# A change to a kernel

A Trainium2 kernel in raw Bass. Each change is traced through the code before it is run; then its result is given, and at the end why.

## The inputs

From the reference program:

~~~python
D_MODEL = 1024
BATCH = 1
SEQ = 512
DEPTH = 2
N_A_LAYERS = DEPTH // 2
N_B_LAYERS = DEPTH - N_A_LAYERS
HEAD_DIM = 64
SB_HEADS = D_MODEL // HEAD_DIM
NSA_HEADS = D_MODEL // HEAD_DIM
NSA_KV_GROUPS = 4
NSA_HPG = NSA_HEADS // NSA_KV_GROUPS
CMP_LEN = 32
CMP_STRIDE = 16
CMP_HIDDEN = 256
SEL_LEN = 64
SEL_TOPK = 16
WINDOW = 512
D_FF = 4 * D_MODEL
ROPE_THETA = 500000.0
ROT_DIM = HEAD_DIM // 4
Q_BLOCK = 128
NORM_EPS = 1e-5
NEG = -1e30
FORCED_SCORE = 1e6
DEPTH_2 = 1
MIX_WIDTH = D_MODEL
SWA_Q_HEADS = 8
SWA_KV_HEADS = 2
SWA_GROUP = SWA_Q_HEADS // SWA_KV_HEADS
WINDOW_2 = 128
BLOCK = 128
DIFF_HEADS = 4
DIFF_VDIM = 2 * HEAD_DIM
SWA_Q_COLS = SWA_Q_HEADS * HEAD_DIM
SWA_KV_COLS = SWA_KV_HEADS * HEAD_DIM
DIFF_QK_COLS = DIFF_HEADS * 2 * HEAD_DIM
DIFF_V_COLS = DIFF_HEADS * DIFF_VDIM
IN_COLS = SWA_Q_COLS + 2 * SWA_KV_COLS + 2 * DIFF_QK_COLS + DIFF_V_COLS
SWA_OUT = SWA_Q_HEADS * HEAD_DIM
DIFF_OUT = DIFF_HEADS * DIFF_VDIM
MEM_LEN = 256
CROSS_HEADS = 4
def setup_inputs(seed=0):
    out = dict(first_inputs(seed))
    for name, value in second_inputs(seed + 1).items():
        if name != "x":
            out[name + "_2"] = value
    return out
def setup_inputs(seed=0):
    import zlib
    import numpy as np
    out = dict(_drawn_inputs(seed))
    spreads = {}
    factors = {'kv_norm': 8.0,
     'nsa_gate_b': 4.53,
     'g_mix_2': 4.641,
     'sinks_2': 8.0,
     'lambda_q1_2': 6.379,
     'lambda_k1_2': 4.569,
     'lambda_k2_2': 4.039,
     'g_diff_2': 5.433,
     'g_cross_2': 8.0,
     'g_mem_2': 8.0,
     'g_mlp_2': 10.011,
     'g_final_2': 8.33}
    for name, (base, spread) in spreads.items():
        noise = np.random.default_rng([zlib.crc32(name.encode()), seed]).standard_normal(out[name].shape)
        drawn = base * np.exp(spread * noise) if base else spread * noise
        out[name] = __import__('jax').numpy.asarray(drawn.astype(out[name].dtype))
    for name, factor in factors.items():
        out[name] = (out[name] * factor).astype(out[name].dtype)
    return out
~~~

## The kernel

This version passes the check below. Parts that the changes do not touch are left out, as marked.

~~~python
import concourse.bass as bass
from concourse import mybir
from concourse.alu_op_type import AluOpType as ALU
from contextlib import ExitStack
import numpy as np
F32 = mybir.dt.float32
F32R = mybir.dt.float32r
I32 = mybir.dt.int32
ACT = mybir.ActivationFunctionType
AXL = mybir.AxisListType
P = 128
S = 512
D = 1024
KT = D // P
QT = S // P
MEM = 256
HD = 64
BLK = 256
# ... lines 19 to 41 left out
def build_program(nc, dram, out):
    b = FIRST
    with ExitStack() as ctx:
        base = [(nc.sbuf_base + 63) // 64 * 64]
        def place(name, shape, dt=F32, at=None):
            size = 4 * int(np.prod(shape[1:]))
            size = (size + 31) // 32 * 32
            if at is None:
                at = base[0]
                base[0] += size
            return nc.alloc_sbuf_tensor_at(name, shape, dt, offset=at)
        def sem(name):
            return ctx.enter_context(nc.semaphore(name))
        KB = 1024
        x = place("x_res", [P, KT, S])
        HOFF = base[0]
        h_hi = place("h_hi", [P, KT, S], F32R)
        h_lo = place("h_lo", [P, KT, S], F32R)
        w_raw = place("w_raw", [P, 2, KT, BLK])
        w_hi = place("w_hi", [P, 2, KT, BLK], F32R)
        w_lo = place("w_lo", [P, 2, KT, BLK], F32R)
# ... lines 63 to 65 left out
        AOFF = base[0]
# ... lines 67 to 69 left out
        rstd = place("rstd", [P, S])
        XOFF = base[0]
# ... lines 72 to 100 left out
        rcol = place("rcol", [P, QT])
# ... lines 102 to 114 left out
        v_early = place("v_early", [P, QT, P], at=OOFF + 26 * KB)
        tok_raw = place("tok_raw", [P, 4, 4, BLK], at=AOFF)
        tok_lo = place("tok_lo", [P, 4, 4, BLK], F32R, at=AOFF)
        tok_hi = place("tok_hi", [P, 4, 4, BLK], F32R, at=AOFF + 16 * KB)
        sum_raw = place("sum_raw", [P, 4, 4, P], at=AOFF + 32 * KB)
# ... lines 120 to 125 stand in the diff
        k_slc = place("k_slc", [P, 4, S], at=AOFF + 32 * KB)
        k_win = place("k_win", [P, 4, S], at=AOFF + 40 * KB)
        q_plain = place("q_plain", [P, KT, S], at=AOFF)
        q_rot = place("q_rot", [P, KT, S], at=AOFF + 16 * KB)
        n_probs = place("n_probs", [P, 4, 2, 5 * P], at=HOFF)
# ... lines 131 to 133 left out
        cpre, cwork, cexpb = (place("c" + n, [P, 2 * BLK], at=OOFF + 2 * i * KB) for i, n in enumerate(("pre", "work", "expb")))
# ... lines 135 to 143 left out
        vd = place("vd", [P, QT, 512], at=AOFF + 28 * KB)
# ... lines 145 to 156 left out
        c_v = place("c_v", [P, 2, D], at=AOFF + 24 * KB)
        mem = place("mem_in", [P, KT, MEM], at=AOFF + 32 * KB)
        m_lo = place("m_lo", [P, KT, MEM], F32R, at=AOFF + 4 * KB)
        m_hi = place("m_hi", [P, KT, MEM], F32R, at=AOFF + 40 * KB)
# ... lines 161 to 165 left out
        ps = ctx.enter_context(nc.psum_tensor("ps", [P, 8, S], F32))
        flat = ps[:, :, :].rearrange("p a b -> p (a b)")
        raw_landed = [sem("raw_landed0"), sem("raw_landed1")]
        hi_ready, split_ready = sem("hi_ready"), sem("split_ready")
        tile_done, tile_free = sem("tile_done"), sem("tile_free")
# ... lines 171 to 175 left out
        sq_ready, acc_ready, sum_done = sem("sq_ready"), sem("acc_ready"), sem("sum_done")
# ... lines 177 to 205 left out
        def wait(eng, s, value):
            if not isinstance(value, int) or value > 0:
                eng.wait_ge(s, value)
        def f32(ap):
            return ap.bitcast(F32)
        def span(start, n):
            return bass.ds(start, n) if not isinstance(start, int) else slice(start, start + n)
        def norm(first, splits, squares, parts):
            return dict(first=first, splits=splits, squares=squares, parts=parts)
        sq, acc, acc2 = nrm[:, 0, :], nrm[:, 1, :], rstd[:, :]
        g_of = lambda name: gain[:, GAINS.index(name), :]
        x_split = lambda g: (x, S, g, h_hi, h_lo)
        NORMS = dict(
            mix0=norm(None, [x_split(g_of("mix0"))], [(x, S, None, acc)], "T"),
# ... lines 220 to 222 left out
            mix2=norm(b["in"] - 4, [x_split(gain12)], [(x, S, None, acc), (x, S, g_of("final1"), acc2)], "double"),
# ... lines 224 to 227 left out
        counts = [0, 0, 0]
        for i, k in enumerate(NORMS.values()):
            k.update(i=i, h0=counts[0], s0=counts[1], a0=counts[2])
            counts[0] += KT * len(k["splits"])
# ... lines 232 to 239 stand in the diff
                act.wait_ge(x_landed[t // 2], 16)
            elif final is not None:
                act.wait_ge(*final)
            else:
                act.wait_ge(tile_free, 4 + 2 * k["first"] + t + 1)
            for src, n, g, hi, lo in k["splits"] if splits else []:
# ... lines 246 to 255 stand in the diff
            m = len(k["splits"])
            for p, (src, n, g, hi, lo) in enumerate(k["splits"] if splits else []):
                dve.wait_ge(hhi_ready, k["h0"] + m * t + p + 1)
                dve.scalar_tensor_tensor(out=lo[:, t, 0:n], in0=src[:, t, :], scalar=g[:, t:t + 1], in1=f32(hi[:, t, 0:n]),
                                         op0=ALU.mult, op1=ALU.subtract).then_inc(h_ready, 1)
            m = len(k["squares"])
            for p, (src, n, g, into) in enumerate(k["squares"] if squares else []):
# ... lines 263 to 270 stand in the diff
            for t in range(first, first + n):
                act.wait_ge(mem_landed, 16)
                act.activation(m_hi[:, t, :], mem[:, t, :], ACT.Copy, scale=g_of("mem")[:, t:t + 1]).then_inc(mem_hi, 1)
                wait(act, mem_added, t - 1)
                act.activation((macc if t == 0 else msq)[:, :], mem[:, t, :], ACT.Square).then_inc(mem_squared, 1)
        def vector_memory(dve, first, n):
            for t in range(first, first + n):
                dve.wait_ge(mem_hi, t + 1)
                dve.scalar_tensor_tensor(out=m_lo[:, t, :], in0=mem[:, t, :], scalar=g_of("mem")[:, t:t + 1], in1=f32(m_hi[:, t, :]),
                                         op0=ALU.mult, op1=ALU.subtract).then_inc(mem_split, 1)
                dve.wait_ge(mem_squared, t + 1)
                if t > 0:
                    wait(dve, mem_added, t - 1)
                    dve.tensor_tensor(macc[:, :], macc[:, :], msq[:, :], ALU.add).then_inc(mem_added, 1)
        MEMORY_TILES = {0: (0, 2), 1: (2, 3), 2: (5, 3)}
        def tensor_root(pe, name):
# ... lines 287 to 293 left out
            else:
                pe.wait_ge(acc_ready, k["a1"])
# ... lines 296 to 306 left out
        def scalar_root(act, name):
# ... lines 308 to 314 left out
            if k["parts"] == "double":
                root(sq, ps[:, 4, :])
                root(rcol[:, :], ps[:, 6, 0:QT], 1)
                root(rstd[:, :], ps[:, 5, :], 1).then_inc(std_ready, 1)
                return
            if k["parts"] == "memory":
                root(mrstd[:, :], ps[:, 5, 0:MEM])
                root(rcol[:, 0:2], ps[:, 6, 0:2]).then_inc(std_ready, 1)
# ... lines 323 to 325 left out
            root(rstd[:, :], ps[:, 4, :]).then_inc(std_ready, 1)
# ... lines 327 to 338 left out
        def vector_final1(first, n):
            def run(dve):
                if first == 0:
                    dve.reciprocal(sq, sq).then_inc(final1_ready, 1)
# ... lines 343 to 348 left out
        def tensor_final(pe):
            k = NORMS["final2"]
            wait(pe, std_ready, k["i"])
            pe.wait_ge(acc_ready, k["a1"])
# ... lines 353 to 364 left out
        def scalar_final(act):
            act.wait_ge(sum_done, NORMS["final2"]["i"] + 1)
            act.activation(rcol[:, :], ps[:, 6, 0:QT], ACT.Sqrt, bias=eps_c[:, 0:1], scale=1.0 / D).then_inc(std_ready, 1)
            act.wait_ge(spread, 2)
            act.activation(rstd[:, :], ps[:, 5, :], ACT.Copy).then_inc(rstd_copied, 1)
        def vector_final(dve):
            dve.wait_ge(std_ready, NORMS["final2"]["i"] + 1)
            dve.reciprocal(rcol[:, :], rcol[:, :]).then_inc(rstd_ready, 1)
            dve.wait_ge(rstd_ready, NORMS["final2"]["i"] + 1)
            for half in (0, 1):
                dve.tensor_tensor(diag[:, 2 * half:2 * half + 2, :], ident[:, :].unsqueeze(1).broadcast_to([P, 2, P]),
                                  rcol[:, 2 * half:2 * half + 2].unsqueeze(2).broadcast_to([P, 2, P]), ALU.mult).then_inc(diag_ready, 1)
# ... lines 377 to 381 left out
        def pool_final(pool):
# ... lines 383 to 387 left out
            for t in POOL_TILES:
                pool.tensor_tensor(x[:, t, :], x[:, t, :], rstd[:, :], ALU.mult).then_inc(xp_ready, 1)
# ... lines 390 to 393 left out
        def scalar_resplit(act):
            act.wait_ge(tile_done, 2 * b["cmp"])
            for t in range(KT):
                act.activation(h_hi[:, t, :], x[:, t, :], ACT.Copy, scale=g_of("mix1")[:, t:t + 1]).then_inc(rhi_ready, 1)
        def vector_resplit(dve):
            for t in range(KT):
                dve.wait_ge(rhi_ready, t + 1)
                dve.scalar_tensor_tensor(out=h_lo[:, t, :], in0=x[:, t, :], scalar=g_of("mix1")[:, t:t + 1],
                                         in1=f32(h_hi[:, t, :]), op0=ALU.mult, op1=ALU.subtract).then_inc(r_ready, 1)
# ... lines 403 to 414 left out
        def scalar_split(act, blk, par, half):
            act.wait_ge(raw_landed[par], 16 * half + 16)
            wait(act, tile_done, 2 * blk - 2)
            act.activation(w_hi[:, par, :, :], w_raw[:, par, :, :], ACT.Copy).then_inc(hi_ready, 1)
        def vector_split(dve, blk, par):
            dve.wait_ge(hi_ready, blk + 1)
            dve.tensor_tensor(w_lo[:, par, :, :], w_raw[:, par, :, :], f32(w_hi[:, par, :, :]), ALU.subtract).then_inc(split_ready, 1)
        def next_split(eng, which, first, i, u):
            nxt = first + u + 1
            if isinstance(i, int) and nxt + 2 * i >= NBLK:
                return
            if which == "scalar":
                scalar_split(eng, nxt + 2 * i, nxt % 2, nxt // 2 + i)
            else:
                vector_split(eng, nxt + 2 * i, nxt % 2)
        def three(pe, o, l_hi, l_lo, r_hi, r_lo, first, last):
            pe.matmul(o, l_hi, r_hi, start=first, stop=False)
            pe.matmul(o, l_hi, r_lo, start=False, stop=False)
            return pe.matmul(o, l_lo, r_hi, start=False, stop=last)
# ... lines 434 to 441 left out
                    scalar_tile(act, "mix0", t, squares=False)
                if c > 0:
                    for t in (2 * c - 2, 2 * c - 1):
                        scalar_tile(act, "mix0", t, splits=False)
        def vector_first(dve):
            for c in range(4):
                dve.wait_ge(*((wf_hi, c + 1) if c < 3 else (hi_ready, 1)))
                dve.tensor_tensor(w_lo[:, 0, part_of_first(c), :], w_raw[:, 0, part_of_first(c), :],
                                  f32(w_hi[:, 0, part_of_first(c), :]), ALU.subtract).then_inc(wf_lo if c < 3 else split_ready, 1)
                for t in (2 * c, 2 * c + 1):
                    vector_tile(dve, "mix0", t, squares=False)
                if c > 0:
                    for t in (2 * c - 2, 2 * c - 1):
                        vector_tile(dve, "mix0", t, splits=False)
        def tensor_first(pe):
            pe.wait_ge(tile_free, 2)
            for k in range(KT):
                if k % 2 == 0:
                    pe.wait_ge(*((wf_lo, k // 2 + 1) if k < 6 else (split_ready, 1)))
                pe.wait_ge(h_ready, k + 1)
                for j in (0, 1):
                    w = slice(j * P, j * P + P)
                    mm = three(pe, ps[:, j, :], w_hi[:, 0, k, w], w_lo[:, 0, k, w], h_hi[:, k, :], h_lo[:, k, :], k == 0, k == KT - 1)
                    if k == KT - 1:
                        mm.then_inc(tile_done, 1)
        def tensor_block_T(pe, blk, par, r_hi, r_lo, n, ready=None, tiles=(0, 1), root=None, order=tuple(range(KT)), last=None, inner=None):
            pe.wait_ge(split_ready, blk + 1)
            for j in tiles:
# ... lines 470 to 480 left out
                mm.then_inc(tile_done, 1)
                if root is not None and j == (NORMS[root]["parts"] == "double"):
                    tensor_root(pe, root)
        def tensor_block_N(pe, blk, par, plan, inner=None):
            a_hi, a_lo = (m_hi, m_lo) if plan is MEMORY else (h_hi, h_lo)
            pe.wait_ge(split_ready, blk + 1)
            for j, parts in plan:
                if inner is not None and j == 1:
                    inner()
                pe.wait_ge(tile_free, 2 * blk + j + 1)
                for tt, c0, cn, at in parts:
                    for k in range(KT):
                        mm = three(pe, ps[:, 2 * par + j, at:at + cn], a_hi[:, k, tt * P:tt * P + P],
# ... lines 494 to 499 stand in the diff
            return (h_ready, NORMS[name]["h0"] + split, len(NORMS[name]["splits"]))
        def run_between(eng, between, i, u):
            if between is not None and isinstance(i, int) and 2 * i + u in between:
                between[2 * i + u](eng)
# ... lines 504 to 511 left out
        def tensor_linear_N(pe, first, n, plan, between=None):
            def step(i, u):
                tensor_block_N(pe, first + 2 * i + u, (first + u) % 2, plan)
                run_between(pe, between, i, u)
            block_steps(pe, n, step)
# ... lines 517 to 523 left out
        def vector_linear(dve, first, n, evacuate, root=None, between=None):
            def step(i, u):
                next_split(dve, "vector", first, i, u)
                if root is not None and isinstance(i, int) and i + u == 0:
                    vector_root(dve, root)
                for j in (0, 1):
                    dve.wait_ge(tile_done, 2 * (first + 2 * i + u) + j + 1)
                    evacuate(i, u, j, 2 * ((first + u) % 2) + j).then_inc(tile_free, 1)
                run_between(dve, between, i, u)
            block_steps(dve, n, step, ahead=max(between) // 2 + 1 if between else 1 if root else 0)
# ... lines 534 to 541 left out
        def vector_residual(dve, name):
            first = NORMS[name]["first"]
            for q in range(4):
                next_split(dve, "vector", first, 0, q)
                for j in (0, 1):
                    t = 2 * q + j
                    dve.wait_ge(tile_done, 2 * first + t + 1)
                    dve.tensor_tensor(x[:, t, :], ps[:, 2 * ((first + q) % 2) + j, :], x[:, t, :], ALU.add).then_inc(tile_free, 1)
# ... lines 550 to 554 left out
        def to_N(dve, dst):
            def evacuate(i, u, j, bank):
                return dve.tensor_tensor(dst[:, 2 * j:2 * j + 2, span(BLK * (2 * i + u), BLK)],
                                         ps[:, bank, :].rearrange("p (a b) -> p a b", a=2),
                                         rcol[:, 2 * j:2 * j + 2].unsqueeze(2).broadcast_to([P, 2, BLK]), ALU.mult)
            return evacuate
        SLOTS = 32
# ... lines 562 to 575 left out
        def late_bank(first, t):
            slot, tiles = (SLOTS - 3, (4, 5, 6, 0)) if t in (4, 5, 6, 0) else (SLOTS - 2, (1, 2, 3, 7))
# ... lines 578 to 586 left out
        def tensor_mlp(pe, m, name):
# ... lines 588 to 594 left out
            def seven_products(slot):
                blk = first + slot
                par = blk % 2
# ... lines 598 to 610 left out
                pe.wait_ge(split_ready, blk + 1)
# ... lines 612 to 614 left out
                product(low + 1, 0, sums(3), tokens(1, 1)).then_inc(tile_done, 2)
            def output(slot):
                blk, v = first + slot, OUTPUT[slot]
                par, c = blk % 2, v // 2
# ... lines 619 to 621 left out
                pe.wait_ge(split_ready, blk + 1)
                for i in range(4):
# ... lines 624 to 629 left out
                    if i % 2:
                        mm.then_inc(tile_done, 1)
            def late_output(slot):
                blk = first + slot
                par = blk % 2
                w = lambda side, k, i: side[:, par, :, :].rearrange("p a b -> p (a b)")[:, S * k + P * i:S * k + P * i + P]
                pe.wait_ge(split_ready, blk + 1)
                pe.wait_ge(tile_free, 2 * blk + 2)
                for i, (t, c) in enumerate(LATE[slot]):
# ... lines 639 to 643 left out
                    if c == 7 and t in (0, 4, 7):
                        mm.then_inc(tile_done, 2)
# ... lines 646 to 658 left out
        def scalar_mlp(act, m, name, following):
            first = b["mlp%d" % m]
            def hidden(slot):
# ... lines 662 to 667 left out
                act.activation(hid_buf[:, :, :], hid_buf[:, :, :], ACT.Square).then_inc(hid_y, 1)
# ... lines 669 to 671 left out
            def plain_quarters(slot):
                blk = first + slot
                par = blk % 2
                act.wait_ge(raw_landed[par], 16 * (blk // 2) + 16)
                act.wait_ge(tile_done, 2 * blk - 2)
                act.activation(w_hi[:, par, 4:8, :], w_raw[:, par, 4:8, :], ACT.Copy).then_inc(plain_high, 1)
                act.activation(quarter(0, 0, w_hi[:, par, :, :]), quarter(0, 0, w_raw[:, par, :, :]), ACT.Copy).then_inc(plain_high, 1)
# ... lines 679 to 684 left out
            def copy_product(slot):
                n = SEVENS * m + HIDDEN[slot] - PLAIN
                act.wait_ge(product_done, n + 1)
                act.activation(first_product[:, :], ps[:, extra_bank(slot) + 1, 0:BLK], ACT.Copy).then_inc(product_copied, 1)
# ... lines 689 to 719 left out
        def vector_mlp(dve, m, name, following):
            first = b["mlp%d" % m]
            def sums_and_lows(slot):
                blk = first + slot
                par = blk % 2
                n = SEVENS * m + HIDDEN[slot] - PLAIN
                raw, hi, lo = (w[:, par, :, :] for w in (w_raw, w_hi, w_lo))
                dve.wait_ge(raw_landed[par], 16 * (blk // 2) + 16)
                dve.wait_ge(tile_done, 2 * blk - 2)
                dve.tensor_tensor(sum_raw[:, 0, :, :], quarter(1, 0, raw), quarter(1, 1, raw), ALU.add).then_inc(sums_made, 1)
# ... lines 730 to 742 left out
                dve.tensor_tensor(sum_lo[:, 3, :, :], sum_raw[:, 3, :, :], f32(sum_hi[:, 3, :, :]), ALU.subtract).then_inc(split_ready, 1)
            def add_products(slot):
# ... lines 745 to 748 left out
                two = lambda bank: ps[:, bank, :].rearrange("p (a b) -> p a b", a=2)
# ... lines 750 to 752 left out
                dve.wait_ge(tile_done, 2 * blk + 2)
                dve.tensor_tensor(q[:, 0:2, :], two(low), twice(first_product[:, :]), ALU.add).then_inc(product_added, 1)
                dve.wait_ge(product_added, 3 * n + 1)
                dve.tensor_tensor(q[:, 2, :], ps[:, c, BLK:2 * BLK], q[:, 1, :], ALU.add).then_inc(product_added, 1)
                dve.wait_ge(product_added, 3 * n + 2)
                dve.tensor_tensor(q[:, 1:4:2, :], twice(ps[:, c, 0:BLK]), q[:, 1:3, :], ALU.add).then_inc(product_added, 1)
                dve.wait_ge(product_added, 3 * n + 3)
                dve.tensor_tensor(q[:, 1:3, :], two(low + 1), q[:, 1:3, :], ALU.add).then_inc(tile_free, 2)
# ... lines 761 to 764 left out
            def plain_hidden(slot):
                blk = first + slot
                wait(dve, hid_ready, 16 * m + HIDDEN[slot])
                for j in (0, 1):
                    dve.wait_ge(tile_done, 2 * blk + j + 1)
# ... lines 770 to 776 left out
            def output(slot):
                blk, v = first + slot, OUTPUT[slot]
                for i in (0, 2):
                    t, bank = 4 * (v % 2) + i, output_bank(blk, slot, i)
                    dve.wait_ge(tile_done, 2 * blk + i // 2 + 1)
                    dve.tensor_tensor(x[:, t:t + 2, :], ps[:, bank:bank + 2, :], x[:, t:t + 2, :], ALU.add).then_inc(tile_free, 1)
            def late_output(t):
                dve.wait_ge(*late_done_at(m, t))
                dve.tensor_tensor(x[:, t, :], ps[:, late_bank(first, t), :], x[:, t, :],
                                  ALU.add).then_inc(late_free_at(m, t)[0], 2 if t in (0, 4, 7) else 1)
            g = NORMS[name]["splits"][0][2]
            x_part = lambda k, side: x[:, k, BLK * side:BLK * side + BLK]
            def token_difference():
                dve.wait_ge(acc_ready, NORMS[name]["a1"])
                dve.tensor_tensor(tok_raw[:, 0, :, :], x[:, 0:4, BLK:2 * BLK], x[:, 0:4, 0:BLK], ALU.subtract).then_inc(tok_made, 1)
            def token_sums():
                dve.wait_ge(tok_gained, m + 1)
                for i, (k0, side, take) in ((2, (4, 1, 0)), (1, (0, 0, 2)), (3, (4, 0, 2))):
                    if i == 1:
                        dve.wait_ge(tok_made, 4 * m + 2)
                    for k in range(4):
                        ins = dve.scalar_tensor_tensor(out=tok_raw[:, i, k, :], in0=x_part(k0 + k, side), scalar=g[:, k0 + k:k0 + k + 1],
# ... lines 799 to 802 left out
                    dve.wait_ge(tok_high, 2 * m + n + 1)
                    dve.tensor_tensor(tok_lo[:, i:i + 2, :, :], tok_raw[:, i:i + 2, :, :], f32(tok_hi[:, i:i + 2, :, :]),
                                      ALU.subtract).then_inc(tok_ready, 1)
            for slot in range(SLOTS):
                blk = first + slot
# ... lines 808 to 813 stand in the diff
                    vector_split(dve, blk + 1, (blk + 1) % 2)
                if slot == 0:
                    vector_root(dve, name)
                    token_difference()
                if slot - 1 in HIDDEN:
# ... lines 819 to 822 left out
                    tokens_low()
                if seven(slot):
                    add_products(slot)
                elif slot in HIDDEN:
                    plain_hidden(slot)
# ... lines 828 to 837 stand in the diff
        BLOCKS = (((0, 0), (0, 3), (1, 3), (2, 3), (3, 3)), ((0, 1), (0, 2), (1, 1), (1, 2), (2, 2)))
        def segment(k, i):
            t = TILES[k % 2][i]
            at = P * (TILES[k % 2][0] + 1) if i else 0
            return t, at, P * (t + 1)
# ... lines 843 to 915 left out
        def scalar_sb(act):
            def beta(k):
                wait(act, k_t, k - 2)
                for i in (0, 1):
                    t, at, w = segment(k, i)
                    act.wait_ge(k_s, 2 * k + i + 1)
                    bank = score_bank(k) + 2 * i
# ... lines 923 to 1116 left out
        def bank(n, i, e):
# ... lines 1118 to 1131 left out
        def blocks(n):
# ... lines 1133 to 1291 left out
        def vector_mixed(dve):
# ... lines 1293 to 1356 left out
            def scale_diff(i):
# ... lines 1358 to 1361 left out
                for h in (2 * i, 2 * i + 1):
                    tiles = od[:, h, :].rearrange("p (a b) -> p a b", a=QT)
# ... lines 1364 to 1541 left out
        def vector_nsa(dve):
            def largest(n):
                g, p, half, br = NSA[n]
                if p is None:
# ... lines 1546 to 1548 left out
                    dve.tensor_tensor(heads(pcmp[:, :]), heads(ps[:, 0, :]), m_cmp[:, :, :].unsqueeze(2).broadcast_to([P, QT, 4, NCP]),
                                      ALU.add).then_inc(n_mx, 2)
# ... lines 1551 to 1563 left out
            def inverse(n):
                g, p, t, br = NSA[n]
                dve.wait_ge(n_p, n + 1)
                if p is None:
                    dve.tensor_reduce(cstat[:, 1, :], rows_of(pcmp[:, :]), AXL.X, ALU.add).then_inc(cs_sum, 1)
                    dve.tensor_tensor(cmp4(cstat[:, 2, :]), gates[:, :, 4 * g:4 * g + 4],
                                      anyv[:, :].unsqueeze(2).broadcast_to([P, QT, 4]), ALU.mult).then_inc(cs_gate, 1)
# ... lines 1571 to 1614 left out
        ROPES = [(rot1, kv_nat[:, 4 + t, :], kv_nat[:, 4 + t, :]) for t in range(4)]
# ... lines 1616 to 1618 left out
        def tensor_rope(pe, first, n):
            for k in range(first, first + n):
                rot, src, dst = ROPES[k]
                wait(pe, rope_b, k - 1)
                pe.matmul(ps[:, rope_bank(k), :], rot[:, :], src, start=True, stop=True).then_inc(rope_mm, 1)
        def vector_rope(dve, first, n):
            for k in range(first, first + n):
                rot, src, dst = ROPES[k]
                wait(dve, rope_ready, k)
                dve.tensor_tensor(rope_t[:, 0, :], src, cosT[:, :], ALU.mult).then_inc(rope_a, 1)
# ... lines 1629 to 1632 left out
                dve.tensor_tensor(dst, rope_t[:, 0, :], rope_t[:, 1, :], ALU.add).then_inc(rope_ready, 1)
# ... lines 1634 to 1649 left out
        def pool_turn(pool, first, n):
            for k in range(first, first + n):
# ... lines 1652 to 1655 left out
                pool.tensor_tensor(inp[:, k, :], inp[:, k, :], swapped[:, k % 8, :], ALU.add).then_inc(r_turned, 1)
        TC = 4 * NCMP
        def tensor_compress(pe):
            for c in range(2):
                for half in range(2):
                    blk = b["cmp"] + 2 * c + half
                    pe.wait_ge(b_split, c + 1)
                    pe.wait_ge(split_ready, blk + 1)
# ... lines 1664 to 1668 left out
                    mm.then_inc(tile_done, 2)
# ... lines 1670 to 1686 left out
        def pool_compress(pool):
# ... lines 1688 to 1691 left out
            for c in range(2):
                for g in range(4):
                    src = kv_nat[HD * (g % 2):HD * (g % 2) + HD, 2 * c + g // 2, :]
                    pool.dma_start(e_cmp[0:HD, c, g, :], src).then_inc(shifted, 16)
                    pool.dma_start(e_cmp[HD:P, c, g, 0:S - 1], src[:, 1:S]).then_inc(shifted, 16)
            pool.wait_ge(shifted, 256)
            for c in range(2):
                wait(pool, b_split, c)
                for g in range(4):
                    e = e_cmp[:, c, g, 0:16 * 32].rearrange("p (n j l) -> p j n l", j=8, l=2)
                    for half in range(2):
                        n = slice(half, half + NCMP)
                        pool.tensor_tensor(b_raw[:, 8 * half:8 * half + 8, g, :], e[:, :, n, 0],
                                           cpos[:, c, 8 * half:8 * half + 8].unsqueeze(2).broadcast_to([P, 8, NCMP]),
                                           ALU.add).then_inc(b_added, 1)
# ... lines 1707 to 1714 left out
        def scalar_rows(c):
            def high(act):
                act.wait_ge(b_added, 8 * (c + 1))
                act.wait_ge(tile_done, 2 * b["kv"])
# ... lines 1719 to 1731 left out
        def vector_compress(dve):
            for q in range(4):
                next_split(dve, "vector", b["cmp"], 0, q)
                c = q // 2
                if q % 2:
                    dve.wait_ge(tile_done, 2 * (b["cmp"] + q + 1))
                    dve.tensor_copy(cpre[0:TC, BLK * c:BLK * c + BLK], ps[0:TC, 2 * (b["cmp"] % 2) + c, 0:BLK]).then_inc(tile_free, 4)
# ... lines 1739 to 1741 left out
        def vector_gelu_argument(dve):
# ... lines 1743 to 1745 left out
            dve.tensor_scalar(hw, hw, 0.044715, 1.0, ALU.mult, ALU.add).then_inc(cgel, 1)
# ... lines 1747 to 1753 left out
        def vector_gelu(dve):
            dve.wait_ge(cexp, 1)
            dve.tensor_scalar(he, he, 1.0, None, ALU.add).then_inc(cgel, 1)
# ... lines 1757 to 1805 left out
        def vector_consts(dve):
# ... lines 1807 to 1814 left out
            dve.tensor_scalar(neglam[:, :], lams[:, 4:5], -LAM_INIT, None, ALU.add).then_inc(lam_s, 1)
# ... lines 1816 to 1819 left out
            dve.engine_nop().then_inc(consts_ready, 1)
# ... lines 1821 to 1823 left out
        def vector_gates(dve):
# ... lines 1825 to 1827 left out
            dve.wait_ge(tile_done, 2 * blk + 1)
            dve.tensor_tensor(gates_T[:, :], ps[:, 2 * (blk % 2), :], rstd[:, :], ALU.mult).then_inc(tile_free, 1)
            vector_rope(dve, 4 + 6, 2)
            dve.wait_ge(tile_done, 2 * blk + 2)
            turned = ps[:, 2 * (blk % 2) + 1, :].rearrange("p (a b) -> p a b", a=QT)[:, :, 0:48]
            dve.tensor_tensor(gates[:, :, :], turned, gb, ALU.add).then_inc(tile_free, 1)
# ... lines 1834 to 1836 left out
            dve.tensor_scalar(gates[:, :, :], gates[:, :, :], 1.0, None, ALU.add).then_inc(gsum, 1)
# ... lines 1838 to 1845 left out
        def _(sp):
# ... lines 1847 to 1857 left out
            for u in (0, 1):
                sp.wait_ge(split_ready, u + 1)
# ... lines 1860 to 1862 left out
            with sp.Fori(2, NBLK // 2) as i:
                for u in (0, 1):
                    sp.wait_ge(split_ready, 2 * i + u - 1)
# ... lines 1866 to 1891 left out
        def _(pe):
            first_values, first_scores, second_scores, stick_rest, last = tensor_sb(pe)
# ... lines 1894 to 1919 left out
            gate, par = b["gate"], b["gate"] % 2
# ... lines 1921 to 1923 left out
            for t in range(QT):
                mm = pe.transpose(ps[:, 2 * par + 1, P * t:P * t + P], gates_T[:, P * t:P * t + P], ident[:, :])
            mm.then_inc(tile_done, 1)
            pe.wait_ge(rope_ready, 6)
            pe.wait_ge(dup_k, 256)
            pe.wait_ge(ccmp_done, 3)
            pe.wait_ge(tile_free, 4 + 2 * b["nsa_o"])
            last = tensor_nsa(pe)
# ... lines 1932 to 1951 stand in the diff
            tensor_mlp(pe, 2, "mlp2")
            tensor_final(pe)
        @block.scalar
        def _(act):
# ... lines 1956 to 2006 left out
        def _(dve):
            for _ in range(4):
                dve.engine_nop().then_inc(tile_free, 1)
# ... lines 2010 to 2018 left out
            for q in range(4):
                blk = b["sb_qkv"] + 8 + q
                next_split(dve, "vector", b["sb_qkv"] + 8, 0, q)
                for j in (0, 1):
                    if q == 3:
                        scan(j)
                    dve.wait_ge(tile_done, 2 * blk + j + 1)
# ... lines 2026 to 2055 left out
            vector_linear(dve, b["in"], 6, to_T(dve, inp), root="mix2",
                          between={1: lambda dve: vector_trig(dve, 0), 2: lambda dve: vector_trig(dve, 1),
                                   3: vector_cosines(0, 3), 4: vector_cosines(3, 3), 5: vector_cosines(6, 3)})
            def ka_va(i, u, j, bank):
                if j == 0:
                    return dve.tensor_tensor(inp[:, 12, :], ps[:, bank, :], rstd[:, :], ALU.mult)
                return dve.tensor_tensor(va_T[:, :], ps[:, bank, :], rstd[:, :], ALU.mult)
# ... lines 2063 to 2088 stand in the diff
            vector_final(dve)
def weight_blocks(w):
    n = w.shape[1] // BLK
    return [np.ascontiguousarray(w[:, BLK * i:BLK * (i + 1)].reshape(KT, P, BLK).transpose(1, 0, 2)) for i in range(n)]
def mlp_blocks(w1, w2):
    hidden = weight_blocks(w1)
    output = [np.ascontiguousarray(w2[S * c:S * c + S, S * half:S * half + S].reshape(4, P, S).transpose(1, 0, 2)).reshape(P, KT, BLK)
# ... lines 2096 to 2099 left out
    for parts in LATE_PARTS:
        part = [w2[S * c:S * c + S, P * t:P * t + P].reshape(4, P, P).transpose(1, 0, 2) for t, c in parts]
        out.append(np.ascontiguousarray(np.concatenate(part, axis=2)).reshape(P, KT, BLK))
# ... lines 2103 to 2114 left out
def constants():
# ... lines 2116 to 2129 left out
    c["ones"] = np.ones((P, P), f)
    c["rot1"] = rotation(HD, 8)
    inv = (f(500000.0) ** (-np.arange(8, dtype=f) * f(2.0) / f(16))).astype(f)
    ang = (np.arange(S, dtype=f)[None, :] * inv[:, None]).astype(f)
    c["cos1"], c["sin1"] = np.ones((P, S), f), np.zeros((P, S), f)
    for p in range(P):
        if p % HD < 16:
            c["cos1"][p], c["sin1"][p] = np.cos(ang[p % 8]), np.sin(ang[p % 8])
    inv2 = (f(10000.0) ** (-np.arange(0, HD, 2, dtype=f) / f(HD))).astype(f)
# ... lines 2139 to 2144 stand in the diff
    blocks += [kv[0], kv[1], kv[2], kv[4], kv[3], kv[5]]
    for c in range(2):
        blocks += weight_blocks(i["cmp_w1"][c][:D]) + weight_blocks(i["cmp_w1"][c][D:])
    wq = i["nsa_w_q"][0]
    blocks += weight_blocks(wq[:, :D])
# ... lines 2150 to 2157 stand in the diff
             i["g_mix_2"][0], i["g_mem_2"][0], i["g_cross_2"][0], i["g_mlp_2"][0], i["g_final_2"]]
    rows = lambda a: np.ascontiguousarray(np.broadcast_to(a, (P,) + a.shape))
    lam = np.stack([i["lambda_q1_2"][0], i["lambda_k1_2"][0], i["lambda_q2_2"][0], i["lambda_k2_2"][0]])
    d = dict(
        wstream=np.stack(blocks), xT=features(i["x"][0]), memT=features(i["mem_2"][0]),
        gains=np.ascontiguousarray(np.stack(gains).reshape(len(GAINS), KT, P).transpose(2, 0, 1)),
        gate_b=rows(i["nsa_gate_b"][0]), sinks=rows(i["sinks_2"][0]), lamw=rows(lam),
        cpos=np.ascontiguousarray(i["cmp_pos"].reshape(2, 16, P).transpose(2, 0, 1)),
        w2c=np.ascontiguousarray(i["cmp_w2"].reshape(2, 2, P, HD).transpose(2, 0, 1, 3)),
# ... lines 2167 to 2180 left out
~~~

## The check

Each version is built for the chip and then run in the instruction-level simulator with its race detector on. The run must end, and the outputs must be finite and agree with the reference within bounds. A version can fail by a data race, a semaphore race, a deadlock, NaN or inf, wrong values, a read of memory that it has not written, or a refusal by the build. The simulator fills memory that was never written with NaN and refuses most reads of bytes that still belong to an earlier tile. The race detector takes semaphore waits and drains, with what follows from them, as order. Queue order serves between TensorE's matmuls and transposes, except in the row-tile case below; on another engine it does not order a compute instruction's write after an earlier compute instruction's read, whatever the distance. It also counts as data races, when nothing orders them, two engines on one PSUM bank and 32-partition quadrant, reads included; two matmuls from different row tiles of one tiling mode into one bank and quadrant; and two Pool instructions in which different Q7 cores both read or both write the same 16 partitions, the cores being counted from each operand's start partition. A wait on an engine's compute instruction covers its earlier compute instructions. Most reads of SBUF or PSUM bytes last written under another tensor's name are refused, padding included.

## Change 1, to the kernel above

~~~diff
--- before.py
+++ after.py
@@ -120,6 +120,7 @@
         sum_lo = place("sum_lo", [P, 4, 4, P], F32R, at=AOFF + 32 * KB)
         sum_hi = place("sum_hi", [P, 4, 4, P], F32R, at=AOFF + 40 * KB)
         first_product = place("first_product", [P, BLK], at=XOFF)
+        sq2 = place("sq2", [P, S], at=XOFF + 2 * KB)
         e_cmp = place("e_cmp", [P, 2, 4, S], at=AOFF)
         kv_nat = place("kv_nat", [P, 8, S], at=AOFF + 16 * KB)
         b_raw = place("b_raw", [P, 16, 4, NCMP], at=AOFF + 40 * KB)
@@ -232,8 +233,14 @@
             counts[1] += KT * len(k["squares"])
             counts[2] += max(0, KT - 1) * len(k["squares"]) + (k["parts"] == "double") - (k["parts"] == "columns")
             k["a1"] = counts[2]
-        def square_of(name, t):
-            return rstd[:, :] if name == "mix0" and t % 2 == 0 else sq
+        def square_of(name, t, p):
+            if name == "mix0":
+                return rstd[:, :] if t % 2 == 0 else sq
+            return sq2[:, :] if p else sq
+        def square_free(k, name, t, p):
+            if name == "mix0":
+                return k["a0"] + t - 2
+            return k["a0"] + len(k["squares"]) * (t - 2) + p + 1 if t > 1 else 0
         def scalar_tile(act, name, t, squares=True, splits=True, final=None):
             k = NORMS[name]
             if name == "mix0":
@@ -246,10 +253,9 @@
                 act.activation(hi[:, t, 0:n], src[:, t, :], ACT.Copy, scale=g[:, t:t + 1]).then_inc(hhi_ready, 1)
             m = len(k["squares"])
             for p, (src, n, g, into) in enumerate(k["squares"] if squares else []):
-                two = name == "mix0"
                 if t > 0:
-                    wait(act, acc_ready, k["a0"] + m * (t - 1 - two) + p)
-                act.activation((into if t == 0 else square_of(name, t))[:, 0:n], src[:, t, :], ACT.Square,
+                    wait(act, acc_ready, square_free(k, name, t, p))
+                act.activation((into if t == 0 else square_of(name, t, p))[:, 0:n], src[:, t, :], ACT.Square,
                                scale=1.0 if g is None else g[:, t:t + 1]).then_inc(sq_ready, 1)
         def vector_tile(dve, name, t, squares=True, splits=True):
             k = NORMS[name]
@@ -263,8 +269,8 @@
                 dve.wait_ge(sq_ready, k["s0"] + m * t + p + 1)
                 if t > 0 and not (k["parts"] == "columns" and t == KT - 1):
                     wait(dve, acc_ready, k["a0"] + m * (t - 1) + p)
-                    dve.tensor_tensor(into[:, 0:n], into[:, 0:n], square_of(name, t)[:, 0:n], ALU.add).then_inc(acc_ready, 1)
-            if k["parts"] == "double" and t == KT - 1:
+                    dve.tensor_tensor(into[:, 0:n], into[:, 0:n], square_of(name, t, p)[:, 0:n], ALU.add).then_inc(acc_ready, 1)
+            if squares and k["parts"] == "double" and t == KT - 1:
                 dve.wait_ge(acc_ready, k["a1"] - 1)
                 dve.scalar_tensor_tensor(out=acc2, in0=acc, scalar=EPS, in1=acc2, op0=ALU.mult, op1=ALU.add).then_inc(acc_ready, 1)
         def scalar_memory(act, first, n):
@@ -494,6 +500,22 @@
                                    a_lo[:, k, tt * P:tt * P + P], w_hi[:, par, k, c0:c0 + cn], w_lo[:, par, k, c0:c0 + cn],
                                    k == 0, k == KT - 1)
                 mm.then_inc(tile_done, 1)
+        def tensor_wide(pe, blk, half, a_hi, a_lo, tiles, first_bank, inner=None):
+            par = blk % 2
+            wide = lambda side, k: side[:, par, :, :].rearrange("p a b -> p (a b)")[:, S * k:S * k + S]
+            pe.wait_ge(split_ready, blk + 1)
+            for t in range(tiles):
+                if inner is not None and t == tiles // 2:
+                    inner()
+                if half == 0:
+                    pe.wait_ge(tile_free, 2 * blk + t + 1)
+                for k in range(4):
+                    mm = three(pe, ps[:, first_bank + t, :], a_hi[:, 4 * half + k, P * t:P * t + P], a_lo[:, 4 * half + k, P * t:P * t + P],
+                               wide(w_hi, k), wide(w_lo, k), half == 0 and k == 0, half == 1 and k == 3)
+                if half == 1 and (t + 1) % (tiles // 2) == 0:
+                    mm.then_inc(tile_done, 1)
+            if half == 0:
+                mm.then_inc(tile_done, 2)
         WHOLE = [(j, [(2 * j + s, 0, BLK, s * BLK) for s in (0, 1)]) for j in (0, 1)]
         MEMORY = [(j, [(j, 0, BLK, 0)]) for j in (0, 1)]
         def ready(name, split=0):
@@ -808,6 +830,8 @@
                 late = 4 * (slot - SLOTS + 2)
                 if late >= 0:
                     late_output(late)
+                if late > 0:
+                    vector_tile(dve, following, late - 1, splits=False)
                 if seven(slot + 1):
                     sums_and_lows(slot + 1)
                 elif blk + 1 < NBLK:
@@ -828,10 +852,13 @@
                 elif slot in OUTPUT:
                     output(slot)
                 if late >= 0:
-                    vector_tile(dve, following, late)
+                    vector_tile(dve, following, late, squares=False)
                     for t in range(late + 1, late + 4):
                         late_output(t)
-                        vector_tile(dve, following, t)
+                        vector_tile(dve, following, t - 1, splits=False)
+                        vector_tile(dve, following, t, squares=False)
+                if late == 4:
+                    vector_tile(dve, following, KT - 1, splits=False)
         PAIRS = 8
         STEPS = 2 * PAIRS
         TILES = ((3, 0), (2, 1))
@@ -1932,20 +1959,21 @@
             tensor_linear_T(pe, b["nsa_o"], 4, o_hi, o_lo, ready=(n_olo, 0, 1), last=last)
             tensor_mlp(pe, 1, "mlp1")
             tensor_linear_T(pe, b["in"], 7, h_hi, h_lo, ready=ready("mix2"), root="mix2")
-            tensor_block_N(pe, b["in"] + 7, (b["in"] + 7) % 2, WHOLE)
+            tensor_wide(pe, b["in"] + 7, 0, h_hi, h_lo, QT, 0)
             pe.wait_ge(tile_free, 4 + 2 * (b["in"] + 7))
             for t in range(QT):
                 mm = pe.transpose(ps[:, 4, P * t:P * t + P], va_T[:, P * t:P * t + P], ident[:, :])
             mm.then_inc(va_turned, 1)
             first_scores, second_scores, mixed_rest, last = tensor_mixed(pe)
             first_scores()
-            tensor_block_N(pe, b["in"] + 8, (b["in"] + 8) % 2, WHOLE, inner=second_scores)
+            tensor_wide(pe, b["in"] + 8, 1, h_hi, h_lo, QT, 0, inner=second_scores)
             mixed_rest()
             tensor_linear_T(pe, b["out"], 4, o_hi, o_lo, ready=lambda k: (f_lo, k + 1) if k < 4 else (d_lo, k - 3),
                             order=(4, 5, 6, 7, 0, 1, 2, 3), last=last)
             tensor_linear_T(pe, b["ckv"], 4, m_hi, m_lo, tokens=MEM, ready=(mem_split, 0, 1), root="mem",
                             between={1: lambda pe: tensor_root(pe, "cross")})
-            tensor_linear_N(pe, b["ckv"] + 4, 4, MEMORY)
+            for q in range(4):
+                tensor_wide(pe, b["ckv"] + 4 + q, q % 2, m_hi, m_lo, 2, 2 * (q // 2))
             between, last = tensor_cross(pe)
             tensor_linear_T(pe, b["cq"], 4, h_hi, h_lo, ready=ready("cross"), between=between)
             tensor_linear_T(pe, b["co"], 4, o_hi, o_lo, ready=lambda k: (c_olo, k // 2 + 1), last=last)
@@ -2063,26 +2091,35 @@
             vector_linear(dve, b["in"] + 6, 1, ka_va)
             vector_cosines(9, 2)(dve)
             vector_final1(0, 3)(dve)
-            vector_linear(dve, b["in"] + 7, 1, to_N(dve, vd))
+            next_split(dve, "vector", b["in"] + 7, 0, 0)
+            dve.engine_nop().then_inc(tile_free, 2)
             vector_cosines(11, 2)(dve)
             vector_final1(3, KT - 3)(dve)
             first, second, mixed_rest = vector_mixed(dve)
             blk = b["in"] + 8
             next_split(dve, "vector", blk, 0, 0)
             first()
-            dve.wait_ge(tile_done, 2 * blk + 1)
-            to_N(dve, vd)(0, 1, 0, 2 * (blk % 2)).then_inc(tile_free, 1)
+            def wide_values(j):
+                dve.wait_ge(tile_done, 2 * blk + j + 1)
+                dve.tensor_tensor(vd[:, 2 * j:2 * j + 2, :], ps[:, 2 * j:2 * j + 2, :],
+                                  rcol[:, 2 * j:2 * j + 2].unsqueeze(2).broadcast_to([P, 2, S]), ALU.mult).then_inc(tile_free, 1)
+            wide_values(0)
             second()
-            dve.wait_ge(tile_done, 2 * blk + 2)
-            to_N(dve, vd)(0, 1, 1, 2 * (blk % 2) + 1).then_inc(tile_free, 1)
+            wide_values(1)
             mixed_rest()
             dve.wait_ge(xn_ready, KT)
             vector_residual(dve, "cross")
             vector_linear(dve, b["ckv"], 4, to_T(dve, c_k, MEM, mrstd), root="mem",
                           between={1: lambda dve: vector_root(dve, "cross")})
-            def memory_v(i, u, j, bank):
-                return dve.tensor_scalar(c_v[:, j, span(BLK * (2 * i + u), BLK)], ps[:, bank, 0:BLK], rcol[:, j:j + 1], None, ALU.mult)
-            vector_linear(dve, b["ckv"] + 4, 4, memory_v)
+            for q in range(4):
+                blk = b["ckv"] + 4 + q
+                vector_split(dve, blk + 1, (blk + 1) % 2)
+                if q % 2 == 0:
+                    dve.engine_nop().then_inc(tile_free, 2)
+                for j in (0, 1) if q % 2 else ():
+                    dve.wait_ge(tile_done, 2 * blk + j + 1)
+                    dve.tensor_scalar(c_v[:, j, S * (q // 2):S * (q // 2) + S], ps[:, 2 * (q // 2) + j, :], rcol[:, j:j + 1], None,
+                                      ALU.mult).then_inc(tile_free, 1)
             vector_linear(dve, b["cq"], 4, to_T(dve, c_q), between=vector_cross(dve))
             vector_residual(dve, "mlp2")
             vector_mlp(dve, 2, "mlp2", "final2")
@@ -2139,6 +2176,9 @@
     c["invf"] = np.ascontiguousarray(inv2[np.arange(P) % 32][:, None])
     c["eps"] = np.tile(np.array([[EPS, EPS * EPS]], f), (P, 1))
     return c
+def wide_blocks(w):
+    return [np.ascontiguousarray(w[S * half:S * half + S, S * c:S * c + S].reshape(4, P, S).transpose(1, 0, 2)).reshape(P, KT, BLK)
+            for c in range(w.shape[1] // S) for half in (0, 1)]
 def layout(i):
     blocks = weight_blocks(i["sb_w_qkv"][0]) + weight_blocks(i["sb_w_o"][0]) + mlp_blocks(i["mlp_w1"][0], i["mlp_w2"][0])
     kv = weight_blocks(i["nsa_w_kv"])
@@ -2150,8 +2190,8 @@
     blocks += weight_blocks(np.concatenate([wq[:, D:], np.zeros((D, BLK - 48), wq.dtype)], axis=1))
     blocks += weight_blocks(i["nsa_w_o"][0]) + mlp_blocks(i["mlp_w1"][1], i["mlp_w2"][1])
     win = weight_blocks(i["w_in_2"][0])
-    blocks += [win[3], win[5], win[4], win[6], win[0], win[1], win[2], win[7], win[8]]
-    blocks += weight_blocks(i["w_out_2"][0]) + weight_blocks(i["w_ckv_2"][0]) + weight_blocks(i["w_cq_2"][0])
+    blocks += [win[3], win[5], win[4], win[6], win[0], win[1], win[2]] + wide_blocks(i["w_in_2"][0][:, 7 * BLK:])
+    blocks += weight_blocks(i["w_out_2"][0]) + weight_blocks(i["w_ckv_2"][0][:, :D]) + wide_blocks(i["w_ckv_2"][0][:, D:]) + weight_blocks(i["w_cq_2"][0])
     blocks += weight_blocks(i["w_co_2"][0]) + mlp_blocks(i["w_up_2"][0], i["w_down_2"][0])
     assert len(blocks) == NBLK
     gains = [i["norm_gain"][0, 0], i["norm_gain"][0, 1], i["kv_norm"], i["norm_gain"][1, 0], i["norm_gain"][1, 1], i["final_norm"],
~~~

### Trace

1. Hunks in order.
- New `sq2`, [P, S] fp32, 2048 bytes at `XOFF + 2 * KB`.
- `square_of` takes p; `square_free` gives the `acc_ready` value ACT waits on before reusing a square buffer.
- `scalar_tile` uses both, `vector_tile` only `square_of`; the "double" tail now needs `squares`.
- New `tensor_wide`: half the contraction per block, up to four banks, own `tile_free`/`tile_done` pattern.
- `vector_mlp`: the adds of tile t-1 move behind `late_output(t)`.
- PE: blocks in+7, in+8 and ckv+4..7 become wide.
- DVE: matching evacuations, with `engine_nop` increments of `tile_free`.
- Host: `wide_blocks`, `layout`.

2. Space and life of `sq2`. `first_product` is 256*4 = 1024 bytes at `XOFF`, so it ends below `XOFF + 2048`. The other occupants of that area are in left-out lines. ACT writes `sq2` in mix2 tile t≥1, and DVE reads it after `sq_ready >= s0 + 2*t + 2`. The first read is thus after a write under that name. Whether a value placed there earlier must survive the end of mlp1 is not shown.

3. Does `square_free` protect reuse? mix2 has m=2. Add (t,p) brings `acc_ready` to a0 + 2(t-1) + p + 1.
- At t=2, p=0, ACT waits a0+1, which is add (1,0). At t=2, p=1 it waits a0+2, add (1,1).
- At t=7, p=1 it waits a0+12, add (6,1).

Each is the last reader of that buffer. With m=1 the value is a0+t-1, as before. For mix0 it is a0+t-2, the old number.

4. At t=1 the wait now vanishes. Who last read `sq`? For the norms after a residual, ACT at t=1 has passed `tile_free` or `final`, incremented by the DVE residual that stands behind every earlier norm's adds. A wait on a DVE instruction covers earlier ones. For final1, which uses `sq`, DVE executes `dve.wait_ge(xn_ready, KT)` before `vector_residual(dve, "cross")`, so ACT's `tile_free` wait carries DVE's reads as well.

5. Double tail. `vector_tile(7, squares=False)` would have waited for a1-1 before the adds of tile 7 existed. `if squares and ...` closes that, since the later `splits=False` call runs it once. Adds: 14, plus the tail 1, equals a1-a0 = 15.

6. New DVE order in `vector_mlp`. Slot 30 (late=0): out 0, split block, low 0; out 1, add 0, low 1; out 2, add 1, low 2; out 3, add 2, low 3. Slot 31: out 4, add 3, split block, low 4; out 5, add 4, low 5; out 6, add 5, low 6; out 7, add 6, low 7; add 7. All eight tiles occur once on both sides.

Can it cycle? ACT square t waits for add t-1, which DVE reaches after out t, needing only PE and the square of t-1. ACT tile t itself needs out t. At slot 31 add 3 precedes `vector_split`, so an ACT stream with either order of tile 4 and its block split proceeds. The scalar body is left out, but no printed wait closes a loop.

7. Parity decides whether `tensor_wide` guards the right banks. Counting `layout`: qkv 12, sb_o 4, mlp 32, kv 6, cmp 4, q 4, gate 1, nsa_o 4, mlp 32 gives in = 99. So in+7 = 106 is even, in+8 = 107, out = 108, ckv = 112, ckv+4 = 116, cq = 120, and the total is 160.

8. Block 106, banks 0..3, waits `tile_free` 213..216. Block B's evacuations reach 4+2B+j+1. Block 104 (banks 0,1) gives 213, 214 and block 105 (banks 2,3) gives 215, 216. Every bank is free when first written. An odd block would have failed here; 106 does not.

9. Accumulation. Each bank gets start at half 0, k=0 and stop at half 1, k=3. One group owns the whole bank, so the zero region in the Trainium skill's "PSUM — Partial Sum Buffer" page is harmless between these groups. `first_scores` runs between the halves, and `second_scores` at t=2 of half 1 while banks 2,3 are open. Do they write banks 0..3? The body of `bank(n, i, e)` is left out. The visible transposes of va use bank 4, and the wait before them, 4+2*106 = 216, gave the older code no proof that banks 0,1 of block 106 were evacuated. Use of 4..7 is consistent with this but not printed.

10. Counts of the input blocks. `tile_done`: 106 adds 2 → 214; 107 adds at t=1 → 215 and t=3 → 216. DVE `wide_values(0)` waits 215 for banks 0,1; `wide_values(1)` waits 216 for banks 2,3. While DVE reads 0,1, PE writes 2,3. `tile_free`: nop → 218, then 219, 220.

11. Suspicion: block 108 writes banks 0,1 after waits of 217, 218, which the nop alone meets, while `wide_values(0)` only yields 219. What orders it? Block 108 also has `ready=(d_lo, ...)` first in its order (4,5,6,7,0..). That operand is the diff attention output, which needs scores and values. The DVE issues `wide_values(0)`, `second()`, `wide_values(1)`, then `mixed_rest()`, where diff scaling such as `od[:, h, :]` is done. PE cannot have d_lo data without DVE work behind both evacuations. The exact increment of `d_lo` is unseen, but the data chain passes DVE's `scale_diff`. Block 109 waits 219, 220, which is proper.

12. Do readers of `vd` still wait enough? Heads 0,1 used to be complete at 218, and now everything is complete at 220. A hidden PE wait of 218 would be too early. Value products belong to `mixed_rest` on PE, issued after block 107; the wait itself is left out. The full count 220 keeps its meaning.

13. Memory blocks. 116: banks 0,1, waits 233, 234 (block 114). 117: no waits, `tile_done` 235, 236. DVE evacuates to 239, 240 after the nop's 238. 118: banks 2,3, waits 237, 238, later than block 115's 235, 236. 119 finishes 239, 240, and DVE reaches 243, 244 after the nop's 242. Block 120 waits 241, 242, behind the reads of banks 0,1 at 239, 240. Block 121 waits 243, 244. No bank is overwritten early.

14. Splits around them. `vector_split(118)` needs ACT's `tile_done` 234, supplied by 116's increment of 2. `vector_split(120)` needs 238, from 118, whose 237, 238 come from the nop at q=0. No cycle. For 107/108, ACT's 214 comes from 106, which needs only 216.

15. Layout. `wide_blocks` puts row 512*half + 128k + p, column 512c + n at 512k + n. `wide(side, k)` reads that, paired with `a_hi[:, 4 * half + k]`. The input tail is 2304-1792 = 512 columns, 2 blocks; ckv's second half is 4 blocks, c outer. `c_v[:, j, S * (q // 2)]` and banks `2 * (q // 2) + j` agree. N=512 fp32 fills exactly one bank. DVE evacuations have one PSUM tensor input and write fp32 SBUF, so they are legal. `wide_values` reads `blk` before the later loop rebinds it.

16. Forecast. Printed counts close everywhere. The riskiest new access is the group held open in banks 0..3 across the score products, whose bank choice is unseen; its first writes are closed by `pe.wait_ge(tile_free, 2 * blk + t + 1)` with an even block. Next come hidden waits on half of `vd`, and the neighbours of `sq2`. If one were to fail, wrong values or a data race would come first. A pass is expected.

Verdict before the run: it passes the check (chance of passing: 77 in 100).

### Result

The version passed the check. It also gave the right result on a Trainium2 chip.

## Why change 1 passed

A near version deadlocked:

~~~text
DeadlockException: Deadlock detected!
simulate(): machine quiescent with 33 timeline(s) still parked — deadlock:
  core 0 I-13636: parked on SemWait { wait: SyncWait { sync_type: semaphore, id: 126, ant_name: Some("sum_done"), wait_mode: sem_ge_imm, wait_value: Some(5), wait_reg: None }, receive_overhead_ns: 8 }
  core 0 I-16598: parked on SemWait { wait: SyncWait { sync_type: semaphore, id: 125, ant_name: Some("acc_ready"), wait_mode: sem_ge_imm, wait_value: Some(42), wait_reg: None }, receive_overhead_ns: 7 }
[cut]
~~~

From that version to this one:

~~~diff
--- before.py
+++ after.py
@@ -271,5 +271,5 @@
                     wait(dve, acc_ready, k["a0"] + m * (t - 1) + p)
                     dve.tensor_tensor(into[:, 0:n], into[:, 0:n], square_of(name, t, p)[:, 0:n], ALU.add).then_inc(acc_ready, 1)
-            if k["parts"] == "double" and t == KT - 1:
+            if squares and k["parts"] == "double" and t == KT - 1:
                 dve.wait_ge(acc_ready, k["a1"] - 1)
                 dve.scalar_tensor_tensor(out=acc2, in0=acc, scalar=EPS, in1=acc2, op0=ALU.mult, op1=ALU.add).then_inc(acc_ready, 1)
~~~

The easiest break was the tail of the doubled norm. `vector_tile` now runs twice per late tile: once with `squares=False` for the low parts, then with `splits=False` for the additions. The tail, which turns `acc` and `acc2` into one sum, must run only in the second call. `if squares and k["parts"] == "double" and t == KT - 1:` ensures that.

The near version lacks `squares and`, so `vector_tile(dve, following, t, squares=False)` at t = 7 enters the tail. Its wait is `k["a1"] - 1`. A parked `acc_ready` wait of 42 fits mix2: four earlier norms of 7 additions give a0 = 28, and 14 additions plus the tail give a1 = 43. By then only tiles 1 to 6 have been added, so the count is 28 + 12 = 40. Additions 41 and 42 are tile 7's, which the same DVE queue issues after this wait, so it can never be met. The wait on `sum_done` for 5 is likely the root of mix2, the fifth norm, parked downstream. The message names no engine, and the counts of the left-out norms are inferred from 42 and 5. The rule comes from the code: a wait cannot depend on increments behind it in its own queue.

The trace in hindsight. The forecast was right. Step 5 decided it: it named `squares` as the guard against waiting for a1-1 before tile 7's additions, and its count 14 + 1 = 15 matches 43 - 28.

Step 11 is false in "Block 109 waits 219, 220, which is proper": 219 is `wide_values(0)`, which reads banks 0 and 1, while block 109's first bank, 2, is read by `wide_values(1)`, counted at 220. That bank, like block 108's, is covered by the chain through `d_lo`.

Steps 2, 4, 6, 9, 11 and 12 leaned on left-out lines: neighbours of `sq2`, the other norms, the scalar order, score banks, `d_lo` and waits on `vd`. The pass settles these for the simulated run. The matching result on a chip shows no harm there, but proves no ordering.

To carry over. When a helper is split into two flagged calls, check that every tail inside it is tied to the flag of the work it waits for, and count the semaphore at the first call's last trip.
